# A change to a kernel

A Trainium2 kernel in raw Bass. Each change is traced through the code before it is run; then its result is given, and at the end why.

## The inputs

From the reference program:

~~~python
D_MODEL = 1024
BATCH = 1
SEQ = 256
DEPTH = 1
DEC_BATCH = 1
DEC_SEQ = 2048
PAST_LEN = 128
MIX_POOL = D_MODEL // 4
MIX_LRU = D_MODEL // 2
MIX_CONV = D_MODEL // 4
MIX_WIDTH = MIX_POOL + MIX_LRU + MIX_CONV
IN_COLS = MIX_POOL + 2 * MIX_LRU + 2 * MIX_CONV
POOL_WINDOWS = (2, 4, 8, 16)
POOL_GROUPS = len(POOL_WINDOWS)
POOL_GROUP_WIDTH = MIX_POOL // POOL_GROUPS
LRU_HEADS = 8
LRU_HEAD_DIM = MIX_LRU // LRU_HEADS
LRU_CONV_WIDTH = 4
RG_C = 8.0
CONV_WIDTH = 31
CONV_GROUPS = 4
N_EXPERTS = 16
CAPACITY_FACTOR = 2
D_FF_EXPERT = 11 * D_MODEL // 8
RMS_EPS = 1e-6
GN_EPS = 1e-5
kernel_name = 'hybrid_pool_rglru_conformer_ec_encoder'
~~~

The reference program's inputs, by name, type and shape:

~~~text
x_prompt: float32 [1, 256, 1024]
x_sample: float32 [1, 2048, 1024]
norm1_g: float32 [1, 1024]
w_in: float32 [1, 1024, 1792]
pool_w: float32 [1, 4, 64, 64]
pool_scale: float32 [1, 256]
lru_conv_w: float32 [1, 4, 512]
lru_conv_b: float32 [1, 512]
lru_wa: float32 [1, 2, 8, 64, 64]
lru_ba: float32 [1, 2, 512]
lru_wx: float32 [1, 2, 8, 64, 64]
lru_bx: float32 [1, 2, 512]
lru_lambda: float32 [1, 2, 512]
conv_dw_w: float32 [1, 31, 256]
conv_dw_b: float32 [1, 256]
conv_gn_g: float32 [1, 256]
conv_gn_b: float32 [1, 256]
conv_pw_w: float32 [1, 256, 256]
conv_pw_b: float32 [1, 256]
w_out: float32 [1, 1024, 1024]
norm2_g: float32 [1, 1024]
router_w: float32 [1, 1024, 16]
exp_w_gate: float32 [1, 16, 1024, 1408]
exp_w_up: float32 [1, 16, 1024, 1408]
exp_w_down: float32 [1, 16, 1408, 1024]
final_g: float32 [1024]
~~~

## The kernel

This version passes the check below. Parts that the changes do not touch are left out, as marked.

~~~python
from contextlib import ExitStack
import concourse.bass as bass
from concourse import mybir
F32 = mybir.dt.float32
F32R = mybir.dt.float32r
BF16 = mybir.dt.bfloat16
I32 = mybir.dt.int32
ALU = mybir.AluOpType
ACT = mybir.ActivationFunctionType
AX = mybir.AxisListType
P = 128
D = 1024
KD = D // P
SAMPLE, PROMPT = 2048, 256
T = SAMPLE + PROMPT
NT = T // P
ST = SAMPLE // P
PTL = PROMPT // P
E = 16
FF = 11 * D // 8
KF = FF // P
CAP_S = 2 * SAMPLE // E
CAP_P = 2 * PROMPT // E
SLOTS = CAP_S + CAP_P
PITCH = 320
BLK = 32
NB = SLOTS // BLK
NLRU = 4
RMS_EPS = 1e-6
# ... lines 30 to 36 left out
C_IDENT, C_MEAN, C_TRI, C_ONES, C_SAME, C_IOTA = 0, 128, 256, 384, 512, 640
# ... lines 38 to 47 left out
V_PWB = V_GNB + 2
V_PSC = V_PWB + 2
V_LRU = V_PSC + 2
L_CW, L_CB, L_BA, L_BX, L_LAM, L_N = 0, 4, 5, 7, 9, 11
V_N = V_LRU + NLRU * L_N
LK = NLRU
# ... lines 54 to 72 stand in the diff
CHUNKS = 2 * KF + KD
PER_SLOT = CHUNKS // RAW
PARTS = P // CAP_P
QD = D // PARTS
# ... lines 77 to 80 left out
def uses(slots, s):
    return slots[:s].count(slots[s])
def wait(eng, sem, value):
    if isinstance(value, int) and value <= 0:
        return
    eng.wait_ge(sem, value)
def apart(eng, passed):
    eng.sem_inc(passed, 1)
class Steps:
    def __init__(self, eng, sem):
        self.eng, self.sem, self.base, self.n = eng, sem, 0, 0
    def done(self, ins):
        ins.then_inc(self.sem, 1)
        self.n += 1
    def wait(self):
        self.eng.wait_ge(self.sem, self.base + self.n)
    def link(self, ins):
        self.done(ins)
        self.wait()
# ... lines 100 to 105 left out
def encoder_layer(nc, x, consts, vecs, norm1_g, w_in, pool_w, lru_wa, lru_wx, conv_pw_w, w_out,
                  norm2_g, router_w, w_gate, w_up, w_down, final_g, y):
    ctx = ExitStack()
    with ctx:
        sem_of = lambda name: ctx.enter_context(nc.semaphore(name))
        base = -(-nc.sbuf_base // 64) * 64
        limit = nc.sbuf_usable_end
        class Region:
            def __init__(self, at):
                self.at = at
            def take(self, name, shape, dt):
                size = 2 if dt == BF16 else 4
                for n in shape[1:]:
                    size *= n
                t = nc.alloc_sbuf_tensor_at(name, shape, dt, offset=self.at)
                self.at = -(-(self.at + size) // 32) * 32
                assert self.at <= limit, (name, self.at, limit)
                return t
# ... lines 124 to 130 left out
        gain_a = keep.take("gain_a", [P, D], F32)
        router = keep.take("router", [P, KD, E], F32)
        ssq = keep.take("ssq", [P, 3, 4], F32)
# ... lines 134 to 151 left out
        bd_pool = lower.take("bd_pool", [P, 2, P], F32)
# ... lines 153 to 158 left out
        n1_x = n1.take("n1_x", [P, N_X, PARTS, QD], F32)
# ... lines 160 to 162 left out
        n1_dev = n1.take("n1_dev", [P, NT, PARTS], F32)
        n1_rstd = n1.take("n1_rstd", [P, NT, PARTS], F32)
# ... lines 165 to 179 left out
        which = late.take("which", [P, 1], I32)
# ... lines 181 to 227 left out
        gathered = s5.take("gathered", [P, NB, QD], F32)
        xT = s5.take("xT", [P, KD, SLOTS], F32)
        y_rows = s5.take("y_rows", [P, NB, QD], F32)
# ... lines 231 to 233 left out
        first_at = Region(gathered_at)
        first_rows = first_at.take("first_rows", [P, 3, D], F32)
        first_even = first_at.take("first_even", [P, 3, D], F32)
        slot_row_at = s5.at
        slot_row = s5.take("slot_row", [P, NT, NB - 1], BF16)
        onehot = s5.take("onehot", [P, NT, P], BF16)
        placed = s5.take("placed", [P, NT, NB - 1, 5], BF16)
        first_idx = s5.take("first_idx", [P, 3], I32)
        assert s5.at <= raw_at, (s5.at, raw_at)
        search = Region(search_at)
        aff_t = search.take("aff_t", [P, T], F32)
        aff_rep = Region(search.at).take("aff_rep", [P, NT, P // E, E], F32)
        over_t = search.take("over_t", [P, T], BF16)
        assert search.at <= raw_at, (search.at, raw_at)
        last = Region(keep.at + 105 * 1024 // 64 * 64)
        last = Region(x_at)
# ... lines 250 to 255 stand in the diff
        down_sb = last.take("down_sb", [P, 2, SLOTS], F32)
        assert last.at <= search_at
        last = Region(slot_row_at)
        fin_x = [last.take(f"fin_x{n}", [P, D], F32) for n in range(4)]
# ... lines 260 to 262 left out
        own_ss = last.take("own_ss", [P, 3, 3], F32)
        own_pre = last.take("own_pre", [P, 2, 3], F32)
        own_sd = last.take("own_sd", [P, 3], F32)
# ... lines 266 to 276 stand in the diff
        resid_parts = resid.rearrange("t (q n) -> (t q) n", n=QD)
        tokens = nc.dram_tensor("tokens", [T, D], F32, kind="Internal").ap()
        token_parts = tokens.rearrange("t (q n) -> (t q) n", n=QD)
        def turned(ap, first=0, count=KD):
            ap = ap.rearrange("p (q k i) -> p q k i", q=PARTS, k=KD)
            return ap[:, :, first:first + count, :].rearrange("p q k i -> p k q i")
        def straight(ap, count=KD):
            return ap.rearrange("p (k q i) -> p k q i", q=PARTS, k=count)
        def gain_of(v):
            return v.rearrange("(k q i) -> q k i", q=PARTS, k=KD)
        ident = cst[:, C_IDENT:C_IDENT + P]
# ... lines 288 to 290 left out
        gain_ld = sem_of("gain_ld")
        bdp_ld = sem_of("bdp_ld")
        bdw_ld = sem_of("bdw_ld")
        act_step, dve_step, pool_step = sem_of("act_step"), sem_of("dve_step"), sem_of("pool_step")
        ident_ld, same_set, glu_sig = sem_of("ident_ld"), sem_of("same_set"), sem_of("glu_sig")
        first_even_a, first_even_d = sem_of("first_even_a"), sem_of("first_even_d")
        n1_xld = [sem_of(f"n1_xld{q}") for q in range(N_X)]
        first_full, first_out = sem_of("first_full"), sem_of("first_out")
        n1_squared, n1_stat = sem_of("n1_squared"), sem_of("n1_stat")
        n1_sd, n1_hr, n1_tr = sem_of("n1_sd"), sem_of("n1_hr"), sem_of("n1_tr")
# ... lines 301 to 334 left out
        hi_done, lo_done, w_used = sem_of("hi_done"), sem_of("lo_done"), sem_of("w_used")
        sig_done, rel, hh_done, hl_done = (sem_of(n) for n in ("sig_done", "rel", "hh_done", "hl_done"))
        oh_ready, list_mm, list_ready, list_moved = (sem_of(n) for n in
            ("oh_ready", "list_mm", "list_ready", "list_moved"))
# ... lines 339 to 345 stand in the diff
        down_turned, part_squared, part_sum, own_root, own_y = (sem_of(n) for n in
            ("down_turned", "part_squared", "part_sum", "own_root", "own_y"))
# ... lines 348 to 350 left out
        FIRST_W = [10, 12, 11, 13, 0, 1, 2, 6]
        FIRST_G = [G_A0, G_G0, G_A1, G_G1, G_P0, G_P1, G_U, G_GT]
        x_rows = lambda t: x[bass.ds(t * P, P), :]
        n1_stat_at = lambda t: ps[:, 4 + t % 4, 0:PARTS]
        first_bank = lambda g, s: 2 * g + s % 2
        first_cols = lambda s: (PAIR * s, PAD + PAIR * s if PAIR * s < SAMPLE else SEQ[1][0])
        pw_bank = lambda j, s: (NS * j + s) % 8
        def wo_in(k):
            if k % 4 < 2:
                return w_ring[:, k % 4, :, :].rearrange("p k n -> p (k n)")
            return rows[:, 7, (k % 4 - 2) * D:(k % 4 - 1) * D]
        W_USED0 = SPLIT
# ... lines 363 to 366 left out
        def f_rows(s):
            return LAST_B[s - NT][1] if s >= NT else P
# ... lines 369 to 375 stand in the diff
                e.wait_ge(f_st[p], 16 * F_SEM[:NT].count(p))
        FIRST_TURN = [(b, k0, 4, 2 * b + k0 // 4) for b in range(2) for k0 in (0, 4)] + [(2, 0, KD, 5)]
        def over_tiles(e, body, step=None, per=0):
# ... lines 379 to 389 left out
        def ring_tiles(e, body, step=None, per=0):
# ... lines 391 to 401 left out
        def _(sp_eng):
            e = sp_eng
            def w_tile_load(n, c, sem):
                for q in range(PARTS):
                    e.dma_start(w_ring[BLK * q:BLK * q + BLK, n, :, :],
                                w_in[QD * q:QD * q + QD, bass.ds(c * P, P)].rearrange("(k i) n -> i k n", i=BLK)
                                ).then_inc(sem, 16)
            def w_load(n, c):
                if n in (2, 3):
                    e.wait_ge(first_full, 2 * N_SEG - 3 + n)
# ... lines 412 to 435 stand in the diff
                n1_load(t)
            def bd_load(l):
# ... lines 438 to 444 left out
            for g in range(4):
                h = g % 2
                e.dma_start(bd_pool[64 * h:64 * h + 64, g // 2, 64 * h:64 * h + 64],
# ... lines 448 to 450 left out
            for n in range(2, 8):
                w_load(n, FIRST_W[n])
            for q in range(PARTS):
                for h in range(2):
                    for r in range(4):
                        at = 512 * h + P * r + BLK * q
                        e.dma_start(router[BLK * r:BLK * r + BLK, 2 * q + h, :], router_w[at:at + BLK, :]
                                    ).then_inc(gain_ld, 16)
# ... lines 459 to 502 left out
            def early_x(t):
# ... lines 504 to 510 left out
                e.dma_start(e_x[t % E_X][:], x_rows(t)).then_inc(ex_ld[t % E_X], 16)
# ... lines 512 to 514 left out
            def s3_load(t, p):
                wait(e, mi_lo, t - 1)
                apart(e, passed)
                e.dma_start(mix_in[:, p, :, :], mix_v[:, 2:2 + LK, bass.ds(t * P, P)]).then_inc(mi_ld[p], 16)
                wait(e, s3_sd, t - 1)
# ... lines 520 to 551 left out
            for t in range(NT):
# ... lines 553 to 557 left out
                if t == 8:
                    e.wait_ge(lru_out, NLRU)
                    store_row(6, 2 + NLRU - 1, 4)
                    for q in range(PARTS):
                        e.dma_start(gain_b[:, q * QD:(q + 1) * QD].rearrange("p (k i) -> p k i", k=KD),
                                    gain_of(norm2_g)[q, :, :].partition_broadcast(P)).then_inc(gain_ld, 16)
# ... lines 564 to 580 left out
            for q in range(PARTS):
                e.dma_start(gain_a[:, q * QD:(q + 1) * QD].rearrange("p (k i) -> p k i", k=KD),
                            gain_of(final_g)[q, :, :].partition_broadcast(P)).then_inc(gain_ld, 16)
            with e.Fori(0, E - 2) as ex:
                for n in range(CHUNKS):
                    e.wait_ge(lo_done, CHUNKS * ex + n + 1)
                    apart(e, passed)
                    m = n + RAW
                    chunk_load(ex + m // CHUNKS, m % CHUNKS)
            def f_load(s):
                f_free(e, s)
                e.dma_start(fin_x[F_XS[s]][:], resid[s * P:(s + 1) * P, :]).then_inc(fx_ld[F_XS[s]], 16)
            def f_store(s):
                e.wait_ge(f_y, s + 1)
                e.dma_start(y[s * P:(s + 1) * P, :], fin_ys[F_YS[s]]).then_inc(f_st[F_SEM[s]], 16)
            def late_load(c):
                e.wait_ge(lo_done, CHUNKS * (E - 2) + c + 1)
                m = c + RAW
                chunk_load(E - 2 + m // CHUNKS, m % CHUNKS)
            for c in range(AHEAD - 1):
                late_load(c)
            for n in range(2 * CHUNKS):
                if n + AHEAD - 1 + RAW < 2 * CHUNKS:
                    late_load(n + AHEAD - 1)
# ... lines 605 to 624 stand in the diff
            for p in range(2):
                e.wait_ge(resid_st[p], 16 * NT // 2)
                e.wait_ge(tok_st[p], 16 * NT // 2)
        @block.gpsimd
        def _(pool):
# ... lines 630 to 632 left out
            e.memset(bd_pool[:], 0.0).then_inc(zeroed, 1)
# ... lines 634 to 674 left out
            def pool_expert(ex, last, before=False):
                if before:
                    for a in range(PARTS):
                        part = slice(BLK * a, BLK * a + BLK)
                        e.tensor_copy(redo_idx[part, 0:2], list_tok[part, a:NB - 1:PARTS]).then_inc(own_set, 1)
                    e.wait_ge(own_set, PARTS)
                    e.tensor_copy(redo_idx[0:BLK, 2:3], list_tok[0:BLK, NB - 1:NB]).then_inc(own_set, 1)
# ... lines 682 to 688 left out
                for c in range(NB):
                    e.wait_ge(y_out, NB * ex + c + 1)
                    apart(e, passed)
                    e.indirect_dma_start(resid_parts, bass.IndirectOffsetOnAxis(ap=idx_cur[:, c:c + 1], axis=0),
                                         y_rows[:, c, :], None, compute_op=ALU.add).then_inc(added, 16)
                e.wait_ge(added, 16 * NB * (ex + 1))
                e.sem_inc(rows_free, 1)
            def own_rows():
                for a in range(PARTS):
                    part = slice(BLK * a, BLK * a + BLK)
                    e.tensor_copy(own_idx[part, 0:2], list_tok[part, a:NB - 1:PARTS]).then_inc(own_set, 1)
                    e.tensor_copy(own_gate[part, 0:2], gate_cur[part, a:NB - 1:PARTS]).then_inc(own_set, 1)
                e.wait_ge(own_set, OWN0 + 2 * PARTS)
# ... lines 702 to 707 stand in the diff
                    e.indirect_dma_start(fin_x[F_XS[s]][0:n, :], None, resid,
                                         bass.IndirectOffsetOnAxis(ap=redo_idx[0:n, b:b + 1], axis=0)
                                         ).then_inc(own_got, 16)
                e.wait_ge(own_got, 16 * 3)
                e.wait_ge(w_used, W_USED0 + CHUNKS * (E - 1) + 2 * KF)
                for b, (first, n) in enumerate(LAST_B):
# ... lines 714 to 717 left out
                for b, (first, n) in enumerate(LAST_B):
                    s = NT + b
                    e.wait_ge(f_y, s + 1)
                    e.indirect_dma_start(y, bass.IndirectOffsetOnAxis(ap=redo_idx[0:n, b:b + 1], axis=0),
                                         fin_ys[F_YS[s]][0:n, :], None).then_inc(own_st, 16)
                e.wait_ge(own_st, 16 * 3)
                for b, (first, n) in enumerate(LAST_B):
                    e.wait_ge(own_y, b + 1)
                    e.indirect_dma_start(y, bass.IndirectOffsetOnAxis(ap=own_idx[0:n, b:b + 1], axis=0),
                                         out_rows[0:n, b, :], None).then_inc(own_st, 16)
# ... lines 728 to 738 left out
        def _(act):
            e = act
            step = Steps(e, act_step)
            def rms(x_ap, junk, which, q, ready):
                one = slice(q, q + 1)
                step.link(e.activation(junk, x_ap, ACT.Square, accum_out=ssq[:, which, one]))
                e.activation(sdev[:, which, one], ssq[:, which, one], ACT.Sqrt, bias=RMS_EPS,
                             scale=1.0 / D).then_inc(ready, 1)
            def n1_squares(t):
                e.wait_ge(n1_xld[t % N_X], 16 * PARTS * (t // N_X + 1))
                for c in range(PARTS):
                    e.activation(n1_sq[:, t % N_SQ, c, :], n1_x[:, t % N_X, c, :], ACT.Square,
                                 accum_out=n1_ss[:, t, c:c + 1]).then_inc(n1_squared, 1)
            def n1_root(t):
                e.wait_ge(n1_stat, t + 1)
                e.activation(n1_dev[:, t, :], n1_stat_at(t), ACT.Sqrt, bias=RMS_EPS, scale=1.0 / D
                             ).then_inc(n1_sd, 1)
            def first_evac(g, s, func=ACT.Identity):
# ... lines 757 to 763 stand in the diff
            n1_squares(2)
            for t in range(2, NT):
                if t + 1 < NT:
                    n1_squares(t + 1)
                n1_root(t)
                if t >= N_LEAD + 1:
                    first_evac((t - N_LEAD - 1) % 2, (t - N_LEAD - 1) // 2)
            for n in range(NT - N_LEAD - 1, 2 * N_SEG - 4):
# ... lines 772 to 775 left out
            e.activation(sp[:, 1, :, :], sp[:, 0, :, :], ACT.Exp, scale=-1.0).then_inc(sp_set, 1)
            done = first_cols(N_SEG - 2)[1]
            e.wait_ge(first_out, 2 * N_SEG - 4)
            e.activation(rows[:, 1, PAD:done], rows[:, 1, PAD:done], ACT.Sigmoid).then_inc(glu_sig, 1)
# ... lines 780 to 783 left out
            def evac(g, row, func, between=(), **kw):
                for s, (t0, c0, n) in enumerate(SEG):
# ... lines 786 to 801 left out
            def gn_affine(i):
                g, b = vec[:, V_GNG + i:V_GNG + i + 1], vec[:, V_GNB + i:V_GNB + i + 1]
                e.wait_ge(gn_sil, i + 1)
                e.activation(rows[:, V[i], LO:HI], rows[:, C[i], LO:HI], ACT.Silu, scale=g, bias=b).then_inc(gn_out, 1)
# ... lines 806 to 832 left out
            for j in range(2):
                for s, (t0, c0, n) in enumerate(SEG):
                    e.wait_ge(seg_full, NS * (G_PW0 + j) + s + 1)
                    e.activation(rows[:, (2, 5)[j], c0:c0 + n], ps[:, pw_bank(j, s), 0:n], ACT.Identity,
                                 bias=vec[:, V_PWB + j:V_PWB + j + 1]).then_inc(seg_out, 1)
# ... lines 838 to 849 left out
            def lru_tile(l, last):
# ... lines 851 to 855 left out
                def gate(d, k):
                    off = (L_BA, L_BX)[k]
                    for s, (t0, c0, n) in enumerate(SEG):
                        e.wait_ge(seg_full, NS * (g0 + 2 * d + k) + s + 1)
                        e.activation(rows[:, 3 * d + k, c0:c0 + n], ps[:, s, 0:n], ACT.Sigmoid,
                                     bias=at(off + d)).then_inc(seg_out, 1)
# ... lines 862 to 877 left out
                for d in range(2):
# ... lines 879 to 881 left out
                    e.activation(r, r, ACT.Tanh, scale=spc(5, d)).then_inc(gate_t, 1)
                if last:
                    early_high(3)
                for d in range(2):
                    e.wait_ge(lru_nb, 2 * l + d + 1)
                    r = rows[:, 3 * d, LO:HI]
                    e.activation(r, r, ACT.Sqrt, scale=-1.0).then_inc(lru_s, 1)
# ... lines 889 to 906 left out
            def mix_hi(t, p, k):
                e.wait_ge(mi_ld[p], 16 * k + 16)
                wait(e, out_full, 2 * (t - 1))
                e.activation(mix_h[:, p, :, :], mix_in[:, p, :, :], ACT.Copy).then_inc(mi_hi, 1)
            def s3_evac(t, p):
                e.wait_ge(s3_tr, t + 1)
                wait(e, rt_full, t - 1)
# ... lines 914 to 930 left out
            def high(ex, m):
                e.wait_ge(raw_ld[m % RAW], 16 * (PER_SLOT * ex + m // RAW + 1))
                e.wait_ge(w_used, CHUNKS * ex + m + 1)
                k = KD if m % CHUNKS < 2 * KF else KF
                e.activation(w_h[:, m % SPLIT, 0:k * P], raw[:, m % RAW, 0:k * P], ACT.Copy
                             ).then_inc(hi_done, 1)
            def x_high(nx, g):
                e.wait_ge(x_turned, 3 * nx + 3)
                if not (isinstance(nx, int) and nx == 0):
                    e.wait_ge(w_used, W_USED0 + CHUNKS * (nx - 1) + 2 * KF)
                e.activation(x_h[:, 4 * g:4 * g + 4, 0:SLOTS], xT[:, 4 * g:4 * g + 4, :], ACT.Copy
                             ).then_inc(xh_done, 1)
            def scaled_rows(ex):
                e.wait_ge(rel, REL0 + PER_REL * (ex + 1))
                e.wait_ge(list_moved, 2 * ex + 2)
                for c in range(NB):
                    e.activation(y_rows[:, c, :], y_rows[:, c, :], ACT.Copy, scale=gate_cur[:, c:c + 1]
                                 ).then_inc(y_out, 1)
            def f_square(s):
                x, w = F_XS[s], f_rows(s)
                if s < NT:
                    e.wait_ge(fx_ld[x], 16 * (uses(F_XS, s) + 1))
                else:
                    e.wait_ge(own_got, 16 * 3)
                if s < F_EARLY:
                    if s:
# ... lines 957 to 970 stand in the diff
                step.wait()
                for b, (first, w) in enumerate(LAST_B):
                    e.wait_ge(part_sum, 3 * (k0 + count - 1) + b + 1)
                    ins = e.activation(own_junk[0:w, b, 0:P * count], out_rows[0:w, b, P * k0:P * (k0 + count)],
# ... lines 975 to 977 left out
                    else:
                        step.link(ins)
                        e.wait_ge(own_set, OWN0 + 2 * PARTS + 3)
                        e.activation(own_sd[0:w, b:b + 1], own_ss[0:w, 2, b:b + 1], ACT.Sqrt,
# ... lines 982 to 989 stand in the diff
                        part_square(1)
# ... lines 991 to 996 stand in the diff
                        e.wait_ge(rel, REL0 + PER_REL * ex + j - 1)
                        e.activation(sig[:, j % 2, :], ps[:, 2 * (j % 2), 0:SLOTS], ACT.Sigmoid
# ... lines 999 to 1002 left out
                        e.activation(h_h[:, j, 0:SLOTS], hid[:, j % 2, :], ACT.Copy).then_inc(hh_done, 1)
                    if ahead and n == 2 * KF:
# ... lines 1005 to 1010 stand in the diff
                part_square(2)
            e.wait_ge(out_full, 2 * NT)
# ... lines 1013 to 1016 left out
            for b, k0, count, bank in FIRST_TURN:
                first, w = LAST_B[b]
                e.wait_ge(x_turned, b + 1)
                e.activation(x_h[:, k0:k0 + count, first:first + w],
                             ps[:, bank, 0:count * w].rearrange("p (k n) -> p k n", n=w), ACT.Copy).then_inc(xh_done, 1)
# ... lines 1022 to 1024 left out
            act_expert(E - 1, True, CHUNKS)
        @block.tensor
        def _(pe):
            e = pe
            e.sem_inc(w_used, W_USED0)
            def turn(bank, src, cols=(0, 4)):
                for k in range(*cols):
                    c = (k - cols[0]) * P
                    ins = e.transpose(ps[:, bank, c:c + P], src(k), ident)
                return ins
            def n1_stat_of(t):
                e.wait_ge(n1_squared, PARTS * (t + 1))
                wait(e, n1_sd, t - 3)
                e.matmul(n1_stat_at(t), same_tok[:].rearrange("p a n -> p (a n)"), n1_ss[:, t, :],
                         start=True, stop=True).then_inc(n1_stat, 1)
            def first_piece(s, g):
# ... lines 1041 to 1045 left out
                if s == 0:
                    e.wait_ge(w_ld[g], 16 * PARTS)
                for k in range(KD):
# ... lines 1049 to 1057 stand in the diff
                    n1_stat_of(N_LEAD + n)
            e.sem_inc(seg_full, 2 * NS)
            def segments(g, mats):
                for s, (t0, c0, n) in enumerate(SEG):
                    wait(e, seg_out, NS * (g - 1) + s + 1)
                    pairs = mats(s, t0, c0, n)
                    for m, (lhs, rhs) in enumerate(pairs):
# ... lines 1065 to 1067 left out
            def z_tile(g, n_tile, between=()):
                slot = n_tile % 2 if isinstance(n_tile, int) else n_tile[1]
                for s, (t0, c0, n) in enumerate(SEG):
                    if isinstance(g, int) and g == G_A1:
                        e.wait_ge(first_out, 2 * N_SEG - (s < 2))
                    else:
                        wait(e, seg_out, NS * (g - 1) + s + 1)
# ... lines 1075 to 1084 left out
            def mean_of(i, *segs):
                e.wait_ge(conv_done, i + 1)
                for s in segs:
                    t0, c0, n = SEG[s]
                    q = NS * i + s
                    wait(e, centred, q - 2)
                    e.matmul(ps[:, 5 + q % 3, 0:n], mean_w, rows[:, (2, 4)[i], c0:c0 + n],
                             start=True, stop=True).then_inc(mean_full, 1)
            def var_of(i):
                for s, (t0, c0, n) in enumerate(SEG):
                    wait(e, seg_out, NS * ((G_VAR0, G_VAR1)[i] - 1) + s + 1)
# ... lines 1096 to 1173 left out
            def s3_turn(t, p):
                e.wait_ge(s3_hr, t + 1)
                wait(e, s3_eva, t)
                wait(e, s3_evd, t)
# ... lines 1178 to 1180 left out
            def s3_logits(t, p):
                e.wait_ge(s3_eva, t + 1)
                e.wait_ge(s3_evd, t + 1)
                wait(e, logit_r, t)
# ... lines 1185 to 1188 left out
            def s3_tile(t, p, k):
                first = isinstance(t, int) and t == 0
# ... lines 1191 to 1193 left out
                wait(e, resid_r, 2 * (t - 1))
                out_half(t, p, 0)
                if isinstance(t, int) and t == 1:
                    e.wait_ge(gain_ld, 16 * (PARTS + 36))
# ... lines 1198 to 1213 left out
            def count(mask):
# ... lines 1215 to 1248 left out
            def slot_list(nx):
                e.wait_ge(oh_ready, 2 * nx + 2)
                wait(e, list_ready, nx)
# ... lines 1252 to 1257 left out
            def down_turn(dd):
                e.wait_ge(rel, REL0 + PER_REL * (E - 1) + KF + dd + 1)
                wait(e, part_sum, 3 * (dd - 1))
# ... lines 1261 to 1263 left out
            def pe_expert(ex, last):
                for n in range(CHUNKS):
                    e.wait_ge(lo_done, CHUNKS * ex + n + 1)
# ... lines 1267 to 1301 left out
                    ins.then_inc(w_used, 1)
# ... lines 1303 to 1327 left out
        def _(dve):
# ... lines 1329 to 1333 left out
            step.link(e.tensor_reduce(tok_sum[:], ident.rearrange("p (a n) -> p n a", n=BLK), AX.X, ALU.add))
            e.tensor_copy(same_tok[:], tok_sum[:].unsqueeze(1).to_broadcast([P, PARTS, BLK])).then_inc(same_set, 1)
            e.wait_ge(gain_ld, 16 * PARTS)
            def normed(out, x_ap, gain, which, q, before):
                one = slice(q, q + 1)
                step.link(e.reciprocal(rstd[:, which, one], sdev[:, which, one]))
                before()
                return e.scalar_tensor_tensor(out=out, in0=x_ap, scalar=rstd[:, which, one], in1=gain[:],
                                              op0=ALU.mult, op1=ALU.mult)
            def n1_turn(t):
                e.wait_ge(n1_hr, PARTS * (t + 1))
# ... lines 1345 to 1355 stand in the diff
                    e.scalar_tensor_tensor(out=n1_h[:, t % 2, c, :], in0=n1_x[:, t % N_X, c, :],
                                           scalar=n1_rstd[:, t, c:c + 1], in1=gain_a[:, 0:QD],
                                           op0=ALU.mult, op1=ALU.mult).then_inc(n1_hr, 1)
# ... lines 1359 to 1362 left out
            e.tensor_copy(iota_bf[:], cst[:, C_IOTA:C_IOTA + BLK]).then_inc(bf_set, 1)
# ... lines 1364 to 1370 left out
            step.link(e.reciprocal(S(3), S(2)))
# ... lines 1372 to 1393 left out
            for i in range(2):
# ... lines 1395 to 1405 left out
                for k in range(1, 31):
                    ins = e.scalar_tensor_tensor(out=rows[:, c, mid], in0=rows[:, v, LO - 15 + k:HI - 15 + k],
# ... lines 1408 to 1418 left out
            def lru_conv(l):
# ... lines 1420 to 1422 left out
                for k in range(1, 4):
                    ins = e.scalar_tensor_tensor(out=c, in0=u[:, LO - 2 + k:HI - 2 + k], scalar=at(L_CW + k),
# ... lines 1425 to 1441 left out
            def pool_mix(i):
# ... lines 1443 to 1460 left out
                step.wait()
# ... lines 1462 to 1497 left out
            def lru_tile(l, last):
# ... lines 1499 to 1532 left out
                step.wait()
# ... lines 1534 to 1562 left out
            def s3_evac(t, p):
                e.wait_ge(s3_tr, t + 1)
                wait(e, rt_full, t - 1)
# ... lines 1566 to 1571 left out
            def s3_tile(t, p, k):
                first = isinstance(t, int) and t == 0
# ... lines 1574 to 1576 left out
                wait(e, resid_st[p], 16 * k)
# ... lines 1578 to 1587 left out
                def free():
                    wait(e, tok_st[p], 16 * k)
                    wait(e, s3_tr, t - 1)
                normed(s3_h[:, p, :], s3_r[:, p, :], gain_b, 1, p, free).then_inc(s3_hr, 1)
            e.wait_ge(gain_ld, 16 * (PARTS + 36))
# ... lines 1593 to 1625 left out
            step.wait()
# ... lines 1627 to 1658 left out
            def low(ex, m):
                e.wait_ge(hi_done, CHUNKS * ex + m + 1)
# ... lines 1661 to 1672 left out
            step.wait()
# ... lines 1674 to 1682 left out
            def one_hots(nx):
                wait(e, list_mm, nx)
# ... lines 1685 to 1687 left out
                step.wait()
# ... lines 1689 to 1698 left out
            def read_list(nx):
                e.wait_ge(list_mm, nx + 1)
                wait(e, list_moved, 2 * nx)
# ... lines 1702 to 1707 left out
                step.link(e.scalar_tensor_tensor(out=idx_next[:], in0=list_tok[:], scalar=float(PARTS),
                                                 in1=cst[:, C_PART:C_PART + 1].to_broadcast([P, NB]),
                                                 op0=ALU.mult, op1=ALU.add))
                e.tensor_tensor(gate_next[:], list_tmp[:], list_sb[:, :, 4], ALU.add).then_inc(list_ready, 1)
            def x_turn(nx, g):
                e.wait_ge(x_got[g], 48 * nx + 16)
                e.transpose(xT[:, :, 3 * BLK * g:3 * BLK * g + 3 * BLK].rearrange("p k (c n) -> p c k n", n=BLK),
                            gathered[:, 3 * g:3 * g + 3, :].rearrange("p c (k i) -> p c k i", i=BLK)
                            ).then_inc(x_turned, 1)
            def first_places():
                for a in range(PARTS):
                    part = slice(BLK * a, BLK * a + BLK)
                    step.done(e.tensor_copy(first_idx[part, 0:2], list_tok[part, a:NB - 1:PARTS]))
                step.done(e.tensor_copy(first_idx[0:BLK, 2:3], list_tok[0:BLK, NB - 1:NB]))
                step.wait()
            def first_low(n):
                b, k0, count, bank = FIRST_TURN[n]
                first, w = LAST_B[b]
                part = x_h[:, k0:k0 + count, first:first + w]
                e.wait_ge(xh_done, n + 1)
                e.tensor_tensor(x_l[:, k0:k0 + count, first:first + w],
                                ps[:, bank, 0:count * w].rearrange("p (k n) -> p k n", n=w), part.bitcast(F32),
                                ALU.subtract).then_inc(xl_done, 1)
            def x_low(nx, g):
                ks = slice(4 * g, 4 * g + 4)
                e.wait_ge(xh_done, 2 * nx + g - 1 + len(FIRST_TURN))
                e.tensor_tensor(x_l[:, ks, 0:SLOTS], xT[:, ks, :], x_h[:, ks, 0:SLOTS].bitcast(F32),
# ... lines 1735 to 1746 stand in the diff
                    cols = slice(QD * r, QD * r + QD)
                    out = y_[0:w, :].rearrange("p (k n) -> p k n", k=KD)[:, :, BLK * r:BLK * r + BLK]
                    ins = e.scalar_tensor_tensor(out=out,
                                                 in0=x[0:w, cols].rearrange("p (k i) -> p k i", k=KD),
                                                 scalar=fin_rs[0:w, s:s + 1],
                                                 in1=gain_a[0:w, cols].rearrange("p (k i) -> p k i", k=KD),
                                                 op0=ALU.mult, op1=ALU.mult)
                ins.then_inc(f_y, 1)
            def part_add(dd):
                for b, (first, w) in enumerate(LAST_B):
                    e.wait_ge(down_turned, 3 * dd + b + 1)
                    e.scalar_tensor_tensor(out=straight(out_rows[0:w, b, P * dd:P * dd + P], 1),
# ... lines 1759 to 1762 left out
            def part_gain(g):
                k0, count = LAST_PART[g]
                for b, (first, w) in enumerate(LAST_B):
                    part = straight(out_rows[0:w, b, P * k0:P * (k0 + count)], count)
                    e.wait_ge(part_squared, 3 * g + b + 1)
                    step.done(e.tensor_tensor(part, part, turned(gain_a[0:w, :], k0, count), ALU.mult))
            def part_mean(g):
                for bs, w in ((slice(0, 2), P), (slice(2, 3), LAST_B[2][1])):
                    if g == 0:
                        step.done(e.tensor_scalar(own_pre[0:w, 0, bs], own_ss[0:w, 0, bs], 1.0 / D, RMS_EPS,
                                                  ALU.mult, ALU.add))
                    else:
                        ins = e.scalar_tensor_tensor(out=own_pre[0:w, 1, bs], in0=own_ss[0:w, 1, bs], scalar=1.0 / D,
                                                     in1=own_pre[0:w, 0, bs], op0=ALU.mult, op1=ALU.add)
                ins.then_inc(own_set, 1) if g else step.wait()
            def own_norm():
                k0, count = LAST_PART[2]
                for b, (first, w) in enumerate(LAST_B):
                    e.wait_ge(own_root, b + 1)
                    step.link(e.reciprocal(own_rs[0:w, b:b + 1], own_sd[0:w, b:b + 1]))
                    done = out_rows[0:w, b, 0:P * k0]
                    part = straight(out_rows[0:w, b, P * k0:D], count)
                    step.done(e.tensor_scalar(done, done, own_rs[0:w, b:b + 1], None, ALU.mult))
                    step.done(e.scalar_tensor_tensor(out=part, in0=part, scalar=own_rs[0:w, b:b + 1],
                                                     in1=turned(gain_a[0:w, :], k0, count),
                                                     op0=ALU.mult, op1=ALU.mult))
                    step.wait()
                    e.sem_inc(own_y, 1)
            def dve_expert(ex, last, at=None):
                for n in range(CHUNKS):
                    ahead = not (last and n + AHEAD >= CHUNKS)
# ... lines 1794 to 1802 left out
                    if n < 2 * KF and n % 2 == 1:
# ... lines 1804 to 1807 left out
                        e.wait_ge(w_used, W_USED0 + CHUNKS * ex + n + 1)
# ... lines 1809 to 1812 left out
                    if n == 10 and not last:
                        read_list(ex + 1)
                    if 2 * KF - 5 <= n < 2 * KF - 2 and not last:
# ... lines 1816 to 1823 stand in the diff
                            e.wait_ge(w_used, W_USED0 + CHUNKS * ex + n + 1)
                        if last:
                            if dd == 0:
# ... lines 1827 to 1839 left out
                            e.wait_ge(w_used, W_USED0 + CHUNKS * ex + n + 1)
# ... lines 1841 to 1847 left out
                        e.transpose(y_rows[:, :, BLK * dd:BLK * dd + BLK],
                                    ps[:, 2 + dd % 2, 0:SLOTS].rearrange("p (c n) -> p c n", n=BLK)
# ... lines 1850 to 1866 left out
            e.wait_ge(gain_ld, 16 * (2 * PARTS + 36))
# ... lines 1868 to 1929 left out
~~~

## The check

Each version is built for the chip and then run in the instruction-level simulator with its race detector on. The run must end, and the outputs must be finite and agree with the reference within bounds. A version can fail by a data race, a semaphore race, a deadlock, NaN or inf, wrong values, a read of memory that it has not written, or a refusal by the build. The simulator fills memory that was never written with NaN and refuses most reads of bytes that still belong to an earlier tile. The race detector takes semaphore waits and drains, with what follows from them, as order. Queue order serves between TensorE's matmuls and transposes, except in the row-tile case below; on another engine it does not order a compute instruction's write after an earlier compute instruction's read, whatever the distance. It also counts as data races, when nothing orders them, two engines on one PSUM bank and 32-partition quadrant, reads included; two matmuls from different row tiles of one tiling mode into one bank and quadrant; and two Pool instructions in which different Q7 cores both read or both write the same 16 partitions, the cores being counted from each operand's start partition. A wait on an engine's compute instruction covers its earlier compute instructions. Most reads of SBUF or PSUM bytes last written under another tensor's name are refused, padding included.

## Change 1, to the kernel above

~~~diff
--- before.py
+++ after.py
@@ -54,19 +54,21 @@
 EARLY_K = [0, 1, 6, 7]
 WO_ORDER = EARLY_K + [2, 3, 4, 5]
 E_X, E_IN, E_MIX, E_PS = 3, 3, 3, 4
-F_GROUP = 3
 F_EARLY, F_ALL = 9, NT + 3
-F_SQUARE = [12 + 6 * (s // F_GROUP) + s % F_GROUP for s in range(F_EARLY)]
-F_SQUARE += [39 + 4 * (s // F_GROUP) + s % F_GROUP for s in range(F_ALL - F_EARLY)]
-F_NORM = [n + F_GROUP for n in F_SQUARE]
-F_LOAD = (11, 38)
-F_XS = [s % 4 if s < F_EARLY else (s - F_EARLY) % 6 for s in range(F_ALL)]
-F_YS = [s % 2 if s < F_EARLY else 2 + (s - F_EARLY) % 3 for s in range(F_ALL)]
-F_SEM = [n if n < 2 else n - 2 for n in F_YS]
+F_SQUARE = [10, 11, 12, 14, 24, 25, 25, 29, 29]
+F_NORM = [13, 14, 15, 26, 26, 27, 28, 30, 32]
+F_LOAD = [7, 7, 8, 9, 14, 15, 16, 27, 27]
+F_SQUARE += [40, 41, 42, 43, 44, 46, 47, 53, 54, 55, 55, 56]
+F_NORM += [43, 44, 45, 46, 47, 48, 53, 54, 55, 56, 57, 58]
+F_LOAD += [37, 37, 38, 39, 40, 41, 42, 45, 46]
+F_GROUPS = [(0, 3), (3, 4), (4, 7), (7, 9), (9, 12), (12, 14), (14, 16), (16, 18), (18, 20), (20, 21)]
+F_XS = [s % 4 if s < F_EARLY else (s - F_EARLY) % 7 for s in range(F_ALL)]
+F_YS = [s % 3 if s < F_EARLY else 3 + s % 3 for s in range(F_ALL)]
+F_SEM = [n % 3 for n in F_YS]
 LAST_B = [(0, P), (P, P), (2 * P, SLOTS - 2 * P)]
 LAST_PART = [(0, 4), (4, 3), (7, 1)]
 LAST_BANK = [(0, 1, 4), (5, 6, 7)]
-N_X, N_SQ, N_LEAD, PAIR = 6, 3, 4, 2 * P
+N_X, N_SQ, N_LEAD, PAIR = 6, 3, 3, 2 * P
 N_SEG = T // PAIR
 RAW, SPLIT = 6, 5
 AHEAD = SPLIT - 1
@@ -250,6 +252,7 @@
         own = last.take("own", [P, 3, D], F32)
         own_junk = last.take("own_junk", [P, 3, D // 2], F32)
         assert last.at <= h_at
+        own_junk_rows = Region(last.at - 4 * D).take("own_junk_rows", [P, D], F32)
         last = Region(gathered_at)
         out_rows = last.take("out_rows", [P, 3, D], F32)
         fin_y = last.take("fin_y", [P, 3, D], F32)
@@ -266,11 +269,11 @@
         own_rs = last.take("own_rs", [P, 3], F32)
         assert last.at <= raw_at
         last = Region(late_at)
-        fin_x += [last.take(f"fin_x{n}", [P, D], F32) for n in range(4, 6)]
+        fin_x += [last.take(f"fin_x{n}", [P, D], F32) for n in range(4, 7)]
         fin_ss = last.take("fin_ss", [P, F_ALL], F32)
         fin_sd = last.take("fin_sd", [P, F_ALL], F32)
         fin_rs = last.take("fin_rs", [P, F_ALL], F32)
-        fin_ys = [fin_x[4][:], fin_x[5][:]] + [fin_y[:, n, :] for n in range(3)]
+        fin_ys = [fin_x[4][:], fin_x[5][:], fin_x[6][:]] + [fin_y[:, n, :] for n in range(3)]
         ps = ctx.enter_context(nc.psum_tensor("ps", [P, 8, 512], F32))
         mixed = nc.dram_tensor("mixed", [D, T], F32, kind="Internal").ap()
         resid = nc.dram_tensor("resid", [T, D], F32, kind="Internal").ap()
@@ -339,7 +342,7 @@
         x_got = [sem_of(f"x_got{g}") for g in range(3)]
         x_turned, xh_done, xl_done = (sem_of(n) for n in ("x_turned", "xh_done", "xl_done"))
         y_out, added, rows_free = sem_of("y_out"), sem_of("added"), sem_of("rows_free")
-        fx_ld = [sem_of(f"fx_ld{p}") for p in range(6)]
+        fx_ld = [sem_of(f"fx_ld{p}") for p in range(7)]
         f_sd, f_y = sem_of("f_sd"), sem_of("f_y")
         f_st = [sem_of(f"f_st{p}") for p in range(3)]
         own_set, own_got, own_st = sem_of("own_set"), sem_of("own_got"), sem_of("own_st")
@@ -369,7 +372,7 @@
         def f_free(e, s):
             if F_XS[s] in F_XS[:s]:
                 e.wait_ge(f_y, s - F_XS[:s][::-1].index(F_XS[s]))
-            if s >= F_EARLY and F_XS[s] in (4, 5):
+            if s >= F_EARLY and F_XS[s] in (4, 5, 6):
                 e.wait_ge(f_st[F_XS[s] - 4], 16 * F_SEM[:F_EARLY].count(F_XS[s] - 4))
         def tiles_stored(e):
             for p in range(3):
@@ -412,24 +415,22 @@
                 elif n > 3:
                     e.wait_ge(seg_full, NS * (FIRST_G[n - 2] + 1))
                 w_tile_load(n % 2, c, w_ld[n % 2])
-            def n1_load(t):
+            def n1_load(t, first=0, end=PARTS):
                 if t >= N_X:
                     e.wait_ge(n1_hr, PARTS * (t - N_X + 1))
-                for q in range(PARTS):
+                for q in range(first, end):
                     e.dma_start(n1_x[BLK * q:BLK * q + BLK, t % N_X, :, :],
                                 x_rows(t)[:, QD * q:QD * q + QD].rearrange("(c n) f -> n c f", n=BLK)
                                 ).then_inc(n1_xld[t % N_X], 16)
-            n1_load(0)
+            n1_load(0, 0, 2)
             e.dma_start(cst[:, 0:P], consts[:, 0:P]).then_inc(ident_ld, 16)
-            for q in range(PARTS):
-                e.dma_start(gain_a[BLK * q:BLK * q + BLK, 0:QD],
-                            norm1_g[QD * q:QD * q + QD].partition_broadcast(BLK)).then_inc(gain_ld, 16)
-            for t in range(1, 4):
-                n1_load(t)
+            n1_load(1)
             w_load(0, FIRST_W[0])
+            n1_load(2)
+            n1_load(3)
+            w_load(1, FIRST_W[1])
             n1_load(4)
             n1_load(5)
-            w_load(1, FIRST_W[1])
             e.dma_start(cst[:, P:C_N], consts[:, P:C_N]).then_inc(cst_ld, 16)
             e.dma_start(vec[:], vecs).then_inc(cst_ld, 16)
             for t in range(N_X, NT):
@@ -605,20 +606,14 @@
                 if n == F_LOAD[0]:
                     e.wait_ge(added, 16 * NB * (E - 2))
                     e.wait_ge(list_mm, E)
-                    for s in range(4):
+                if n == F_LOAD[F_EARLY]:
+                    e.wait_ge(added, 16 * NB * (E - 1))
+                for s in range(NT):
+                    if F_NORM[s] == n:
+                        f_store(s)
+                for s in range(NT):
+                    if F_LOAD[s] == n:
                         f_load(s)
-                if n == F_LOAD[1]:
-                    e.wait_ge(added, 16 * NB * (E - 1))
-                    for s in range(F_EARLY, F_EARLY + 6):
-                        f_load(s)
-                if n in F_NORM:
-                    s = F_NORM.index(n)
-                    if s < NT:
-                        f_store(s)
-                    if s + 4 < F_EARLY:
-                        f_load(s + 4)
-                    if F_EARLY <= s and s + 6 < NT:
-                        f_load(s + 6)
             for p in range(3):
                 e.wait_ge(f_st[p], 16 * F_SEM[:NT].count(p))
             e.wait_ge(own_st, 16 * 6)
@@ -702,6 +697,7 @@
                 e.tensor_copy(own_idx[0:BLK, 2:3], list_tok[0:BLK, NB - 1:NB]).then_inc(own_set, 1)
                 e.tensor_copy(own_gate[0:BLK, 2:3], gate_cur[0:BLK, NB - 1:NB]).then_inc(own_set, 1)
                 e.wait_ge(own_set, OWN0 + 2 * PARTS + 2)
+                e.wait_ge(w_used, W_USED0 + CHUNKS * (E - 1) + 15)
                 for b, (first, n) in enumerate(LAST_B):
                     s = NT + b
                     f_free(e, s)
@@ -757,7 +753,15 @@
                 t0, c0 = first_cols(s)
                 e.wait_ge(first_full, 2 * s + g + 1)
                 e.activation(rows[:, g, c0:c0 + PAIR], ps[:, first_bank(g, s), 0:PAIR], func).then_inc(first_out, 1)
+            for q in range(2, PARTS):
+                e.dma_start(n1_x[BLK * q:BLK * q + BLK, 0, :, :],
+                            x_rows(0)[:, QD * q:QD * q + QD].rearrange("(c n) f -> n c f", n=BLK)
+                            ).then_inc(n1_xld[0], 16)
             e.wait_ge(zeroed, 5)
+            e.activation(ssq[:, 0, 0:1], bd_pool[:, 0, 0:1], ACT.Sqrt, bias=RMS_EPS, scale=1.0 / D)
+            for q in range(PARTS):
+                e.dma_start(gain_a[BLK * q:BLK * q + BLK, 0:QD],
+                            norm1_g[QD * q:QD * q + QD].partition_broadcast(BLK)).then_inc(gain_ld, 16)
             for t in range(2):
                 n1_squares(t)
                 n1_root(t)
@@ -957,14 +961,23 @@
                         step.wait()
                     junk = ps[:, 5:7, :].rearrange("p b n -> p (b n)")
                 else:
-                    junk = out_rows[0:w, s % F_GROUP, :]
+                    if s < 16:
+                        junk = out_rows[0:w, (s - F_EARLY) % 3, :]
+                    else:
+                        e.wait_ge(w_used, W_USED0 + CHUNKS * (E - 1) + 2 * KF)
+                        step.wait()
+                        junk = own_junk_rows[0:w, :]
                 step.done(e.activation(junk, fin_x[x][0:w, :], ACT.Square, accum_out=fin_ss[0:w, s:s + 1]))
-                if s % F_GROUP == F_GROUP - 1:
-                    step.wait()
-                    for first, end in ((s - 2, s + 1),) if s < NT else ((s - 2, s), (s, s + 1)):
-                        w = f_rows(end - 1)
+                for first, end in F_GROUPS:
+                    if s == end - 1:
+                        step.wait()
+                        w = f_rows(s)
                         e.activation(fin_sd[0:w, first:end], fin_ss[0:w, first:end], ACT.Sqrt,
                                      bias=RMS_EPS, scale=1.0 / D).then_inc(f_sd, 1)
+            def f_squares(at, n):
+                for s in range(F_ALL):
+                    if at is not None and F_SQUARE[s] == at + n:
+                        f_square(s)
             def part_square(g):
                 k0, count = LAST_PART[g]
                 e.wait_ge(w_used, W_USED0 + CHUNKS * (E - 1) + 2 * KF)
@@ -982,8 +995,6 @@
                                      bias=own_pre[0:w, 1, b:b + 1], scale=1.0 / D).then_inc(own_root, 1)
             def act_expert(ex, last, at=None):
                 for n in range(CHUNKS):
-                    if at is not None and at + n in F_SQUARE:
-                        f_square(F_SQUARE.index(at + n))
                     if last and n == 2 * KF + 4:
                         part_square(0)
                     if last and n == 2 * KF + 7:
@@ -991,6 +1002,8 @@
                     ahead = not (last and n + AHEAD >= CHUNKS)
                     if ahead and n != 2 * KF:
                         high(ex, n + AHEAD)
+                    if n < 2 * KF:
+                        f_squares(at, n)
                     if n < 2 * KF and n % 2 == 0:
                         j = n // 2
                         e.wait_ge(w_used, W_USED0 + CHUNKS * ex + n + 1)
@@ -1005,6 +1018,8 @@
                         high(ex, n + AHEAD)
                     if n in (2 * KF + 1, 2 * KF + 2) and not last:
                         x_high(ex + 1, n - 2 * KF - 1)
+                    if n >= 2 * KF:
+                        f_squares(at, n)
                 if not last:
                     scaled_rows(ex)
                     return
@@ -1049,9 +1064,13 @@
                     ins = e.matmul(ps[:, first_bank(g, s), 0:PAIR], w_ring[:, g, k, :], normT[:, k, t0:t0 + PAIR],
                                    start=k == 0, stop=k == KD - 1)
                 ins.then_inc(first_full, 1)
+            def unread_start(count):
+                for n in range(count):
+                    e.matmul(ps[:, 3, 0:P], ident, ident, start=True, stop=True)
             e.wait_ge(same_set, 1)
             for t in range(N_LEAD):
                 n1_stat_of(t)
+                unread_start((3, 4, 5)[t])
             for n in range(2 * N_SEG):
                 first_piece(n // 2, n % 2)
                 if N_LEAD + n < NT:
@@ -1345,11 +1364,10 @@
                 e.transpose(normT[:, :, t * P:(t + 1) * P].rearrange("p k (c n) -> p c k n", n=BLK),
                             n1_h[:, t % 2, :, :].rearrange("p c (k i) -> p c k i", i=BLK)).then_inc(n1_tr, 1)
             for t in range(NT):
-                e.wait_ge(n1_sd, t + 1)
-                step.done(e.reciprocal(n1_rstd[:, t, :], n1_dev[:, t, :]))
                 if t:
                     n1_turn(t - 1)
-                step.wait()
+                e.wait_ge(n1_sd, t + 1)
+                step.link(e.reciprocal(n1_rstd[:, t, :], n1_dev[:, t, :]))
                 if t >= 2:
                     e.wait_ge(n1_tr, t - 1)
                 for c in range(PARTS):
@@ -1735,12 +1753,11 @@
                                 ALU.subtract).then_inc(xl_done, 1)
             def f_norm(s):
                 x, y_, w = fin_x[F_XS[s]], fin_ys[F_YS[s]], f_rows(s)
-                if s % F_GROUP == 0:
-                    for first, end in ((s, s + 3),) if s < NT else ((s, s + 2), (s + 2, s + 3)):
-                        r = f_rows(end - 1)
-                        e.wait_ge(f_sd, s // F_GROUP + 1 + (first > s))
-                        step.done(e.reciprocal(fin_rs[0:r, first:end], fin_sd[0:r, first:end]))
-                    step.wait()
+                for g, (first, end) in enumerate(F_GROUPS):
+                    if s == first:
+                        r = f_rows(s)
+                        e.wait_ge(f_sd, g + 1)
+                        step.link(e.reciprocal(fin_rs[0:r, first:end], fin_sd[0:r, first:end]))
                 if uses(F_YS, s):
                     e.wait_ge(f_st[F_SEM[s]], 16 * uses(F_SEM, s))
                 for r in range(PARTS):
@@ -1816,8 +1833,9 @@
                         x_turn(ex + 1, n - 2 * KF + 5)
                     if n in (2 * KF + 2, 2 * KF + 3) and not last:
                         x_low(ex + 1, n - 2 * KF - 2)
-                    if at is not None and at + n in F_NORM:
-                        f_norm(F_NORM.index(at + n))
+                    for s in range(F_ALL):
+                        if at is not None and F_NORM[s] == at + n:
+                            f_norm(s)
                     if n >= 2 * KF:
                         dd = n - 2 * KF
                         if not last:
~~~

### Trace

1. The diff, in order.
- Schedule lists: F_SQUARE, F_NORM (21 entries each), F_LOAD (18), ten F_GROUPS, F_XS over 7 slots, F_YS over 3 early and 3 late outputs, F_SEM = n % 3, N_LEAD 4 to 3.
- SBUF: own_junk_rows over the last 4096 bytes of own_junk; fin_x6 at late_at; fin_ys gains it; fx_ld has 7.
- f_free: slots 4, 5, 6 also wait on f_st.
- SP start: tile 0 split, gain_a loads moved away, load order changed. SP end: loads and stores by list.
- Pool: one w_used wait. ACT start: two n1_x DMAs, one Sqrt of bd_pool into ssq, four gain_a DMAs.
- ACT end: junk by s, group roots, f_squares positions. PE: unread_start into bank 3. DVE: n1 order, group reciprocals, norms by list.

2. n1_xld[0]. SP loads quarters 0 and 1, ACT loads quarters 2 and 3, each adding 16. The reader waits `16 * PARTS` = 64, so all four must land. Tile 6 adds to the same semaphore only after `n1_hr` >= 4, which follows that wait. Closed.

3. gain_ld. Can DVE's wait for 64 be met by router loads, which also increment gain_ld? The gain_a DMAs are now on ACT's queue. SP issues `n1_load(6)` first, which waits `n1_hr` >= 4. DVE increments n1_hr only after its own `e.wait_ge(gain_ld, 16 * PARTS)`. The router DMAs follow, so only the gain_a loads can meet 64.

4. The new Sqrt reads bd_pool[:, 0, 0:1]. Pool's memset increments zeroed and ACT waits for 5. The count matches the wait that already stood there. SP later writes bd_pool. It has passed n1_hr, hence n1_sd from n1_root(0), an ACT instruction after the Sqrt, so the read is over. ssq is in keep; the printed early code has no other user of it.

5. unread_start: 3, 4 and 5 matmuls of ident by ident into bank 3, columns 0 to 127, one bank, fp32. PE has waited same_set, which DVE raises after reading ident. Statistics use banks 4 to 7. Bank 3 is next written by first_piece(1, 1), also TensorE with start=True. No other engine is in bank 3 before first_full. Legal and ordered.

6. N_LEAD = 3. PE runs stat 0, 1, 2, piece 0, stat 3, piece 1, stat 4 and so on. Piece n needs tiles up to 2*(n//2)+1, at most n+1; statistics up to n+2 precede it. Piece 2 needs the turn of tile 3, done by DVE at the top of t = 4, before it waits for n1_sd 5. ACT evacuates m at t = m+4, after root m+4, whose stat follows piece m+1. Piece n needs evacuation n-4, at ACT t = n, whose stat n is earlier. No cycle. The last trip t = 17 evacuates 13; `range(14, 14)` is empty. The next wait, `2 * N_SEG - 4` = 14, is met. n1_sq slot t%3 is reused after n1_stat >= t-1, which covers tile t-3.

7. DVE n1 loop. At t the turn of t-1 waits n1_hr 4*t, then the reciprocal is linked before use, then `n1_tr` >= t-1 frees n1_h slot t%2. The step count is unchanged.

8. Early loads: tiles 0 to 3 at SP n = 7, 7, 8, 9. At n = 7 SP waits list_mm 16 and the adds of experts 0 to 13. SP has already loaded chunks up to 7+3+6 = 16, while DVE reaches read_list at n = 10 needing chunk 14 at most. No deadlock there. Tile 4 at 14 needs norm 0 (13); 5 at 15 needs 14; 6 at 16 needs 15; 7 and 8 at 27 need norms 3 and 4 (26).
Roots: group 0 after square 2 at 12, norm 13; group 1 after 14; group 2 after 25, norm 26; group 3 after 29, norm 30. Tiles 7 and 8 are squared before scaled_rows(14), so the loads precede expert 14's adds.

9. Late slots. Tiles 9 to 15 use slots 0 to 6, 16 and 17 use 0 and 1, 18 to 20 use 2, 3, 4. Tile 16 loads at 45 after norm 9 (43), 17 at 46 after 44. Slots 4, 5, 6 wait f_st[0..2] >= 48, the three early stores each. SP issues these loads at 40 to 42, before stores 9 to 11 at 43 to 45, so no later store can fill the count. Pool's wait for slot 4 follows f_y 14, and norm 12 already waited f_st[0] >= 64. Norm 18 waits 16*6 = 96: stores 0, 3, 6, 9, 12, 15.
SP ends with six stores on each semaphore, matching the count.

10. Late junk. Tiles 9 to 15 use out_rows slot (s-9)%3. Tile 12 reuses slot 0 after the group wait at 11; 15 reuses it after the wait at 13. DVE's part_add writes come at n >= 52, after norm 14 at 48 waited that group's f_sd. gathered, xT and y_rows lie below out_rows and fin_y; SP's wait for added 16*NB*15 reaches ACT through fx_ld and DVE through f_sd.

11. own_junk_rows covers own_junk b = 1 and 2. Tiles 16 to 20 wait w_used + 22, as part_square does, so x_h and x_l are free. Each also runs `step.wait()`, so 16 to 20 do not overwrite each other in flight. part_square starts with step.wait(), which covers them. The reverse: at n = 26 part_square(0) writes own_junk, then f_square(20) writes the same bytes on 32 partitions. Its step.wait() orders them if part_square(0) counts in step; otherwise nothing printed does. The lines that mark g = 0 (975 to 977) are left out; no verdict can rest on them. Nobody reads junk, so values are safe either way.

12. Deadlock late: norm 16 at 54 needs square 17 at 54; norm 18 at 56 needs square 19 at 55; norm 20 at 58 needs square 20 at ACT 56, behind part_square(0), which waits part_sum 12. That is part_add(3), whose down tile is n = 25; its exact place is left out. Pool's wait for `w_used` + 15 depends only on PE at n = 14, and ACT first needs own_got at 55.

13. Early junk is banks 5 and 6, now from n = 10 instead of 12. The list's bank is left out, so a clash with read_list at DVE n = 10 cannot be shown. fin_x6 adds 4096 bytes at late_at; who lies above is left out too.

14. Weighing. Every printed chain closes: semaphore totals, slot reuse, startup order. The riskiest new access is tile 20's write to own_junk_rows behind part_square(0); the closing line is `step.wait()` just before it, provided part_square(0) is counted there. Should that fail, a data race would be the first fault. The forecast is that the version passes.

Verdict before the run: it passes the check (chance of passing: 66 in 100).

### Result

The version failed with a data race.

~~~text
RaceCondition: Single-core race (core 0)
WRITE(own_junk_rows_153) without proper synchronization with prior op WRITE(own_junk_152) which is Activation instruction #1481, but this WRITE is only synchronized with Activation instructions through #1479.
Prior Instruction I-2968 : ACT Activation wait:S[part_sum]>=11 out=[dt.float32@own_junk_152_set+512:[[1536, 128], [1, 512]], dt.float32@own_ss_164_set+1:[[9, 128], [1, 1]]] in=[dt.float32@out_rows_154_set+1024:[[3072, 128], [1, 512]], 0, 1, 0] func=ActivationFunctionType.Square  update:S[part_squared]++1
Current Instruction I-2974 : ACT Activation wait:S[act_step]>=55 out=[dt.float32@own_junk_rows_153_set:[[1024, 32], [1, 1024]], dt.float32@fin_ss_171_set+20:[[21, 32], [1, 1]]] in=[dt.float32@fin_x4_168_set:[[1024, 32], [1, 1024]], 0, 1, 0] func=ActivationFunctionType.Square  update:S[act_step]++1
~~~

## Trying a fix

Step 11 named this pair: `part_square(0)` wrote `own_junk` at b = 1 (#1481, I-2968, `part_sum` 11), raising `part_squared`, so `f_square(20)` (I-2974, `act_step` >= 55) is synchronized with ACT only through #1479. Tile 20 must first wait for `part_squared` 3, which also covers b = 2.

~~~diff
--- before.py
+++ after.py
@@ -967,4 +967,6 @@
                         e.wait_ge(w_used, W_USED0 + CHUNKS * (E - 1) + 2 * KF)
                         step.wait()
+                        if s == F_ALL - 1:
+                            e.wait_ge(part_squared, len(LAST_B))
                         junk = own_junk_rows[0:w, :]
                 step.done(e.activation(junk, fin_x[x][0:w, :], ACT.Square, accum_out=fin_ss[0:w, s:s + 1]))
~~~

Tiles 16 to 19 are squared before n = 26, so only tile 20 needs the wait. Its three increments come from `part_square(0)`, issued just before on ACT; those of `part_square(1)` follow the wait in ACT order, and its opening `step.wait()` covers tile 20. That adds no cycle and no space. The remaining risk is a second fault in the last norms or stores, though their printed counts close, which makes passing likely. Chance of passing: 88 in 100.

The patched version passed the check.

The run confirms that waiting for `part_squared` 3 closes the reported race and that no second fault stood behind it; the patched version was not run on a chip. The patch cures the fault with the order that b = 1 and b = 2 need. It makes tile 20's square wait until the three squares of `part_square(0)` have completed. The line that raises `part_squared` for g = 0 is left out: the message shows it for b = 1, and `part_gain(0)` waits for counts 1 to 3. Tile 20 could instead be squared ahead of that call, whose opening `step.wait()` would then order the pair.

## Why change 1 failed

The deciding rule is the checker's: queue order on ScalarE does not order these writes, and `step.wait()` covers only what `done` or `link` counted and what came before it. Before the change tile 20 was squared at n = 23, ahead of `part_square(0)`, into `out_rows`, so its output shared no bytes with `own_junk`.

On a chip (not run) the overlapping bytes are discarded squares that no printed line reads. The sums go to separate `fin_ss` and `own_ss`, so only the checker objects.

The trace in hindsight. Step 11 found the exact pair, "part_square(0) writes own_junk", then "f_square(20) writes the same bytes", and set it aside because the lines that mark g = 0 are left out. Step 14 named `step.wait()` as the closing line on the unproved condition that `part_square(0)` is counted in `step`. Its "Every printed chain closes" was false for this pair, which no printed line ordered.

Printed code pointed to the answer. DVE's `part_gain` executes `e.wait_ge(part_squared, 3 * g + b + 1)`, so the squares of g = 0 have to signal `part_squared`. The printed `step.link(ins)` in `part_square` stands under an `else:`, followed by the final root with `own_pre[0:w, 1, b:b + 1]`, which belongs to the last group.

The trace's remark that junk values are safe was right but does not satisfy the checker. The counts 96 for norm 18, 64 for norm 12 and `part_sum` 12 hold, and the patched version passed with them unchanged.

To carry over. When a new scratch view overlaps an old one on an engine other than TensorE, list which semaphore each earlier writer increments: `step.wait()` covers an instruction only if it, or a later one on that engine ahead of the wait, is counted in `step`, and the consumer's wait shows the signal even when the producer's line is hidden.
